# A change to a kernel

A Trainium2 kernel in Tile for eight cores. Each change is traced through the code before it is run; then its result is given, and at the end why.

## The inputs

From the reference program:

~~~python
D_MODEL = 1024
BATCH = 1
SEQ = 512
DEPTH = 1
MEM_LEN = 256
MOBA_HEADS = 8
MOBA_HEAD_DIM = 64
MOBA_BLOCK = 256
MOBA_TOPK = 3
FOX_HEADS = 8
FOX_HEAD_DIM = 64
MEM_HEADS = 4
MEM_HEAD_DIM = 128
Q_BLOCK = 128
ROPE_THETA = 500000.0
ROPE_FRACTION_DIV = 4
N_BRANCHES = 3
D_FF = ((-((-8 * D_MODEL) // 3)) + 255) // 256 * 256
NORM_EPS = 1e-6
MOBA_WIDTH = MOBA_HEADS * MOBA_HEAD_DIM
FOX_WIDTH = FOX_HEADS * FOX_HEAD_DIM
MEM_WIDTH = MEM_HEADS * MEM_HEAD_DIM
IN_SIZES = (MOBA_WIDTH,) * 3 + (FOX_WIDTH,) * 3 + (FOX_HEADS, MEM_WIDTH) + (D_MODEL,) * N_BRANCHES
D_IN = sum(IN_SIZES)
kernel_name = "hybrid_moba_fox_memory_layer"
_drawn_inputs = setup_float32
def setup_float32(seed: int = 0) -> dict:
    key = jax.random.key(0)
    ks = jax.random.split(key, 24)
    L = DEPTH
    def normal(k, shape, scale):
        return jax.random.normal(k, shape, jnp.float32) * scale
    def gain(k, shape):
        return 1.0 + 0.1 * jax.random.normal(k, shape, jnp.float32)
    return {
        "x": normal(ks[0], (BATCH, SEQ, D_MODEL), 1.0),
        "mem": normal(ks[1], (BATCH, MEM_LEN, D_MODEL), 1.0),
        "g_mix": gain(ks[2], (L, D_MODEL)),
        "w_in": normal(ks[3], (L, D_MODEL, D_IN), D_MODEL ** -0.5),
        "b_forget": 4.0 + 0.5 * jax.random.normal(ks[4], (L, FOX_HEADS), jnp.float32),
        "g_q_moba": gain(ks[5], (L, MOBA_HEAD_DIM)),
        "g_k_moba": gain(ks[6], (L, MOBA_HEAD_DIM)),
        "g_q_fox": gain(ks[7], (L, FOX_HEAD_DIM)),
        "g_k_fox": gain(ks[8], (L, FOX_HEAD_DIM)),
        "g_q_mem": gain(ks[9], (L, MEM_HEAD_DIM)),
        "g_k_mem": gain(ks[10], (L, MEM_HEAD_DIM)),
        "g_mem": gain(ks[11], (L, D_MODEL)),
        "w_mem_kv": normal(ks[12], (L, D_MODEL, 2 * MEM_WIDTH), D_MODEL ** -0.5),
        "w_br_moba": normal(ks[13], (L, MOBA_WIDTH, D_MODEL), MOBA_WIDTH ** -0.5),
        "w_br_fox": normal(ks[14], (L, FOX_WIDTH, D_MODEL), FOX_WIDTH ** -0.5),
        "w_br_mem": normal(ks[15], (L, MEM_WIDTH, D_MODEL), MEM_WIDTH ** -0.5),
        "w_out": normal(ks[16], (L, D_MODEL, D_MODEL), D_MODEL ** -0.5),
        "g_ffn": gain(ks[17], (L, D_MODEL)),
        "w_gate": normal(ks[18], (L, D_MODEL, D_FF), D_MODEL ** -0.5),
        "w_up": normal(ks[19], (L, D_MODEL, D_FF), D_MODEL ** -0.5),
        "w_down": normal(ks[20], (L, D_FF, D_MODEL), D_FF ** -0.5),
    }
def setup_float32(seed=0):
    import zlib
    import numpy as np
    out = dict(_drawn_inputs(seed))
    spreads = {}
    factors = {'g_q_moba': 5.983,
     'g_k_moba': 5.891,
     'g_q_fox': 4.584,
     'g_k_fox': 4.977,
     'g_q_mem': 8.0,
     'g_k_mem': 8.0,
     'g_mem': 6.234}
    for name, (base, spread) in spreads.items():
        noise = np.random.default_rng([zlib.crc32(name.encode()), seed]).standard_normal(out[name].shape)
        drawn = base * np.exp(spread * noise) if base else spread * noise
        out[name] = jnp.asarray(drawn.astype(out[name].dtype))
    for name, factor in factors.items():
        out[name] = (out[name] * factor).astype(out[name].dtype)
    return out
def setup_inputs():
    return {k: jnp.asarray(v).astype(jnp.bfloat16) for k, v in setup_float32(0).items()}
~~~

## The kernel

This version passes the check below. Parts that the changes do not touch are left out, as marked.

~~~python
from contextlib import ExitStack
import ml_dtypes
import numpy as np
from concourse import mybir, bass
bf = mybir.dt.bfloat16
f32 = mybir.dt.float32
AF = mybir.ActivationFunctionType
OP = mybir.AluOpType
AX = mybir.AxisListType
G = [list(range(8))]
ALL = ("core_a", "core_b", "hbm")
EPS = 1e-6
def input_shard_spec():
    return {
        "w_br_moba": (None, None, ALL),
        "w_br_fox": (None, None, ALL),
        "w_br_mem": (None, None, ALL),
        "w_out": (None, None, ALL),
        "w_gate": (None, None, ALL),
        "w_up": (None, None, ALL),
        "w_down": (None, ALL, None),
    }
def kernel(tc, ins, outs):
    _body(tc, ins, outs)
def _body(tc, ins, outs):
    nc = tc.nc
    V, S, P, T = nc.vector, nc.scalar, nc.gpsimd, nc.tensor
    x, mem, w = ins["x"], ins["mem"], ins["w_in"]
    out = outs[0]
    S.preload_act_table_set("natural_log_exp_and_others")
    def after(a, *bs):
        for b in bs:
            tc.add_manual_dep(a.ins, b.ins.name, mybir.DependencyInfo(mybir.DependencyClass.NoSync, mybir.DependencyReason.DATA),
# ... lines 34 to 51 left out
    sb = es.enter_context(tc.sbuf_pool(name="sb", bufs=1))
    wk = es.enter_context(tc.sbuf_pool(name="wk", bufs=2))
    w1 = es.enter_context(tc.sbuf_pool(name="w1", bufs=1))
    banks = [es.enter_context(tc.psum_pool(name=f"bank{i}", bufs=1)) for i in range(8)]
    def bank(i, shape, dt=f32):
        return banks[i].tile(shape, dt, name=f"b{i}", tag="b")
    yall = [sb.tile([128, 8, 256], bf, name=f"yall{c}") for c in range(2)]
    ycall = sb.tile([128, 8, 256], bf, name="ycall")
    mall = [sb.tile([128, 8, 128], bf, name=f"ma{c}") for c in range(4)]
# ... lines 61 to 67 stand in the diff
        r = left.pop(0)
        inc = cc.remote_dma_broadcast_einops(dst, src, remote_sem=r, **{kind: pat})
        cc.wait_inc(r, inc, acquire=[dst])
    idt = sb.tile([128, 128], bf, name="idt")
    S.dma_start(out=idt[:], in_=cbd[:, 0:128])
    cbt = sb.tile([128, 4, 128], bf, name="cbt")
# ... lines 74 to 80 stand in the diff
    wmv = sb.tile([128, 8, 128], bf, name="wmv")
    wc = sb.tile([128, 8, 128], bf, name="wc")
    def cols(src, o, n):
# ... lines 84 to 91 stand in the diff
    pid = nc.sync.partition_id()
    pidv = nc.vector.partition_id()
    h2 = pid // 2
    for b in range(2):
        if b == 1:
            nc.sync.dma_start(out=wq[0][:, :, 192:193], in_=cols(w, pid + 3072, 1))
        for j in range(3):
            nc.sync.dma_start(out=wq[1 - b][:, :, j * 64:j * 64 + 64],
                              in_=cols(w, pid * 64 + (b * 3 + j) * 512, 64))
    bfo = sb.tile([128, 1], bf, name="bfo")
    nc.sync.dma_start(out=bfo[:], in_=ins["b_forget"][0:1, bass.ds(pid, 1)].to_broadcast([128, 1]))
    cft = sb.tile([128, 2, 4, 16], f32, name="cft")
    nc.sync.dma_start(out=cft[:].rearrange("p a b c -> p (a b c)"), in_=cfd[:, :])
    grope = sb.tile([128, 2, 16], bf, name="grope")
    nc.sync.dma_start(out=grope[:, 0, :], in_=ins["g_q_moba"][0:1, 0:16].to_broadcast([128, 16]))
# ... lines 107 to 114 stand in the diff
    nc.sync.dma_start(out=gmemb[:, 0, :], in_=ins["g_q_mem"][0:1, :].to_broadcast([128, 128]))
    nc.sync.dma_start(out=gmemb[:, 1, :], in_=ins["g_k_mem"][0:1, :].to_broadcast([128, 128]))
    nc.sync.dma_start(out=wmv[:], in_=cols(ins["w_mem_kv"], h2 * 128 + 512, 128))
    grA = sb.tile([16, 128], bf, name="grA")
    S.dma_start(out=grA[0:8, :], in_=ins["g_mix"][0].rearrange("(k p) -> k p", p=128))
    S.dma_start(out=grA[8:16, :], in_=ins["g_mem"][0].rearrange("(k p) -> k p", p=128))
    grB = sb.tile([10, 128], bf, name="grB")
    P.dma_start(out=grB[0:1, 64:128], in_=ins["g_q_moba"][0:1, :])
    P.dma_start(out=grB[0:1, 0:64], in_=ins["g_q_fox"][0:1, :])
    P.dma_start(out=grB[1:2, 64:128], in_=ins["g_k_moba"][0:1, :])
    P.dma_start(out=grB[1:2, 0:64], in_=ins["g_k_fox"][0:1, :])
    P.dma_start(out=grB[2:10, :], in_=ins["g_ffn"][0].rearrange("(k p) -> k p", p=128))
    wg = sb.tile([128, 8, 384], bf, name="wg")
    for b in range(3):
# ... lines 129 to 145 stand in the diff
    with tc.manual_schedule():
        wz = sb.tile([128, 512], bf, name="wz")
        V.memset(wz[:], 0.0)
        ones = sb.tile([128, 1], bf, name="ones")
        V.memset(ones[:], 1.0)
        sel = sb.tile([33, 128], bf, name="sel")
        V.memset(sel[:], 0.0)
# ... lines 153 to 159 left out
        V.memset(epst[:], EPS)
        one1 = sb.tile([128, 1], f32, name="one1")
        V.memset(one1[:], 1.0)
        def warm(n):
            d = bank(7, [128, 512])
            for _ in range(n):
                T.matmul(d[:], lhsT=wz[:, 0:128], rhs=wz[:], start=True, stop=True)
        own = sb.tile([128, 1], bf, name="own")
        V.tensor_copy(own[:], wz[:, bass.ds(pidv % 2, 1)])
        warm(6)
        gT = sb.tile([128, 26], f32, name="gT")
        gqk = sb.tile([128, 128], f32, name="gqk")
        ropeC = sb.tile([128, 4, 2, 16], f32, name="ropeC")
        ropeS = sb.tile([128, 4, 2, 16], f32, name="ropeS")
        gqc = sb.tile([128, 1], f32, name="gqc")
# ... lines 175 to 181 stand in the diff
        def rstat_eps(i, n):
            V.tensor_scalar(stat[:, i:i + n, 2], stat[:, i:i + n, 0], EPS / 1024, EPS * EPS, OP.mult, OP.add)
        def rstat(i, n, eps=True):
            if eps:
                rstat_eps(i, n)
            S.activation(stat[:, i:i + n, 1], stat[:, i:i + n, 0], AF.Ln, bias=epst[:], scale=1.0 / 1024)
            S.activation(stat[:, i:i + n, 1], stat[:, i:i + n, 1], AF.Exp, scale=-0.5)
        tps = {}
        fillers = []
        def gap():
            if fillers:
                fillers.pop(0)()
        def transp(key, src, b):
            tps[key] = tp = bank(b, [128, 8, 128], bf)
            for k in range(8):
                T.transpose(tp[:, k, :], src[:, k * 128:k * 128 + 128], idb)
# ... lines 198 to 203 left out
        def heads(pj):
            return pj[:, 0:512].rearrange("p (b c) -> p b c", b=2)
        class Pair:
            def __init__(self, p):
                self.p = p
                self.pj = [None, None]
            def proj(self, i, b):
                if self.pj[i] is None:
                    self.pj[i] = bank(2 * self.p + i, [128, 512])
                n = 193 - b
                for k in range(8):
                    T.matmul(self.pj[i][:, 256 * b:256 * b + n], lhsT=xT[:, 2 * self.p + i, k, :], rhs=wq[b][:, k, 0:n],
                             start=(k == 0), stop=(k == 7))
            def norm_sq(self, i):
                if i == 0:
                    self.sq = w1.tile([128, 2, 4, 64], f32, name="sqq")
                S.activation(self.sq[:, i].rearrange("p (b s) d -> p b (s d)", b=2), heads(self.pj[i])[:, :, 0:128], AF.Square)
            def norm_ss(self):
                p, pj = self.p, self.pj
                ps = slice(2 * p, 2 * p + 2)
                ss = wk.tile([128, 2, 4], f32, name="ss")
                V.tensor_reduce(ss[:].rearrange("p t a -> p (t a)"), self.sq[:].rearrange("p t a d -> p (t a) d"), axis=AX.X, op=OP.add)
                gap()
                V.scalar_tensor_tensor(ss[:], ss[:], 1.0 / 64, stat[:, ps, 2].unsqueeze(2).to_broadcast([128, 2, 4]), OP.mult, OP.add)
                self.sc = wk.tile([128, 2, 4], f32, name="sc")
                S.activation(self.sc[:], ss[:], AF.Ln)
                S.activation(self.sc[:], self.sc[:], AF.Exp, scale=-0.5)
            def forget(self, mid=None):
                p, pj = self.p, self.pj
                ps = slice(2 * p, 2 * p + 2)
                self.z = wk.tile([128, 2], f32, name="z")
                self.fa = wk.tile([128, 2], f32, name="fa")
                for i in range(2):
                    V.scalar_tensor_tensor(self.z[:, i:i + 1], pj[i][:, 192:193], stat[:, 2 * p + i, 1:2], bfo[:], OP.mult, OP.add)
                if mid is not None:
                    mid()
                gap()
                V.scalar_tensor_tensor(self.fa[:], self.z[:], -1.0, self.z[:], OP.mult, OP.min)
                S.activation(self.fa[:], self.fa[:], AF.Exp)
                S.activation(self.fa[:], self.fa[:], AF.Ln, bias=one1[:])
            def scale(self):
                p, pj, sc = self.p, self.pj, self.sc
                self.qk = qk = wk.tile([128, 2, 2, 2, 64], bf, name="qk")
                for i in range(2):
                    V.tensor_tensor(qk[:, i].rearrange("p s b d -> p b s d"),
                                    heads(pj[i])[:, :, 0:128].rearrange("p b (s d) -> p b s d", s=2),
                                    sc[:, i].rearrange("p (b s) -> p b s", b=2).unsqueeze(3).to_broadcast([128, 2, 2, 64]), OP.mult)
                ra = w1.tile([128, 2, 2, 2, 16], f32, name="ra")
                xr = qk[:, :, :, 1, 0:16]
                gap()
                V.tensor_tensor(ra[:, 0], xr, ropeC[:, 2 * p:2 * p + 2], OP.mult)
# ... lines 255 to 265 left out
            def vals(self):
                for i in range(2):
                    S.activation(vv[2 * self.p + i][:], heads(self.pj[i])[:, :, 128:192], AF.Copy, scale=stat[:, 2 * self.p + i, 1:2])
            def turn(self, bk, bq):
                p, qk = self.p, self.qk
                tk, tq = bank(bk, [128, 2, 128], bf), bank(bq, [128, 2, 128], bf)
                for s, d in ((1, tk), (0, tq)):
                    for i in range(2):
                        T.transpose(d[:, i, :], qk[:, i, s].rearrange("p b d -> p (b d)"), idb)
                V.tensor_scalar(kT[:, 2 * p:2 * p + 2, :], tk[:], gkc[:], None, OP.mult)
                S.activation(qT[p][:], tq[:], AF.Copy, scale=gqc[:])
# ... lines 277 to 302 left out
        class Attn:
            def __init__(self, t, *bs, pr=None):
                self.t, self.n, self.bs = t, 128 * (t + 1), bs
                self.nm = w1.tile([128, 2], f32, name=f"nm{t}")
                self.rs = w1.tile([128, 2], f32, name=f"rs{t}")
                self.pr = sb.tile([128, 2, 128 * (t + 1)], bf, name=f"pr{t}") if pr is None else pr
                self.s = [None, None]
            def scores(self, part=False):
                t, n = self.t, self.n
                self.s = [bank(b, [128, n])[:] for b in self.bs]
                for h in (1, 0):
                    T.matmul(self.s[h], lhsT=qT[t // 2][h * 64:h * 64 + 64, t % 2, :],
                             rhs=kT[h * 64:h * 64 + 64, 0:t + 1, :].rearrange("p a b -> p (a b)"), start=True, stop=False)
                for h in (1, 0):
                    T.matmul(self.s[h][:, n - 128:n], lhsT=idb, rhs=msk, start=False, stop=(h == 1))
                if not part:
                    self.scores_b()
            def scores_b(self):
                T.matmul(self.s[0], lhsT=sel[:], rhs=cka[:, 0:self.n], start=False, stop=True)
            def top(self, hs=(1, 0)):
                for h in hs:
                    V.tensor_reduce(self.nm[:, h:h + 1], self.s[h], axis=AX.X, op=OP.max, negate=True)
            def exp(self, hs=(1, 0)):
                for h in hs:
                    S.activation(self.pr[:, h, :], self.s[h], AF.Exp, bias=self.nm[:, h:h + 1], accum_out=self.rs[:, h:h + 1])
# ... lines 328 to 330 left out
            def diag(self, E):
                self.dg = sb.tile([128, 2, 128], bf, name=f"dg{self.t}")
                for h in (1, 0):
                    if E is S:
                        S.activation(self.dg[:, h, :], idb, AF.Copy, scale=self.ri[:, h:h + 1])
                    else:
                        V.tensor_scalar(self.dg[:, h, :], idb, self.ri[:, h:h + 1], None, OP.mult)
            def turn(self, *bs):
                t = self.t
                self.pt = [None, None]
                if len(bs) == 1:
                    self.one = bank(bs[0], [128, 2, t + 1, 128])
                    self.pt = [self.one[:, 0], self.one[:, 1]]
                else:
                    self.one = None
                    self.pt = [bank(b, [128, t + 1, 128])[:] for b in bs]
                for h in (1, 0):
                    for j in range(t + 1):
                        T.matmul(self.pt[h][:, j, :], lhsT=self.pr[:, h, j * 128:j * 128 + 128], rhs=self.dg[:, h, :], start=True, stop=True)
            def evac(self, act=True):
                p = sb.tile([128, 2, self.t + 1, 128], bf, name=f"ptb{self.t}")
                self.pts = [p[:, 0], p[:, 1]]
                if self.one is not None:
                    (S.copy if act else V.tensor_copy)(p[:], self.one[:])
                else:
                    q = sb.tile([128, self.t + 1, 128], bf, name=f"pta{self.t}")
                    self.pts[1] = q[:]
                    (S.copy if act else V.tensor_copy)(q[:], self.pt[1])
                    S.copy(p[:, 0], self.pt[0])
            def pv(self, b):
                t = self.t
                self.y = y = bank(b, [128, 128])
                for h in (1, 0):
                    for j in range(t + 1):
                        T.matmul(y[h * 64:h * 64 + 64, :], lhsT=vv[j][:, h, :], rhs=self.pts[h][:, j], start=(j == 0), stop=(j == t))
            def done(self):
# ... lines 367 to 369 left out
                bcast(yall[t // 2][:, :, ts], ymf[t // 2][:, ts], "R p f -> S p R f")
        wkl = sb.tile([128, 8, 128], bf, name="wkl")
        wcl = sb.tile([128, 8, 128], bf, name="wcl")
        wkh = sb.tile([128, 8, 128], bf, name="wkh")
        wch = sb.tile([128, 8, 128], bf, name="wch")
        xhT = sb.tile([128, 2, 8, 128], bf, name="xhT")
        ftmp = [sb.tile([128, 8, 128], f32, name=f"ftmp{i}") for i in range(2)]
        def fold1(src, go, tmp):
            P.tensor_tensor(tmp[:], src[:], gT[:, go:go + 8].unsqueeze(2).to_broadcast([128, 8, 128]), OP.mult)
        def fold2(tmp, hi, lo):
# ... lines 380 to 453 stand in the diff
                V.reciprocal(ri[:], self.rs[:])
                gap()
                self.dg = w1.tile([128, 2, 128], bf, name="dgm")
                for t in range(2):
                    V.tensor_scalar(self.dg[:, t, :], idb, ri[:, t:t + 1], None, OP.mult)
            def pturn(self, b):
                self.pt = pt = bank(b, [128, 2, 256])
                for t in range(2):
                    for j in range(2):
                        T.matmul(pt[:, j, t * 128:t * 128 + 128], lhsT=self.pr[:, t, j * 128:j * 128 + 128], rhs=self.dg[:, t, :],
                                 start=True, stop=True)
            def pevac(self):
                self.pts = w1.tile([128, 2, 256], bf, name="ptsm")
                V.tensor_copy(self.pts[:], self.pt[:])
# ... lines 468 to 474 stand in the diff
        gas = {}
        def rows_r(b):
            rbp = bank(b, [128, 512])
            for t in range(4):
                T.matmul(rbp[:, t * 128:t * 128 + 128], lhsT=rb[:, t:t + 1].to_broadcast([128, 128]), rhs=idb, start=True, stop=True)
            return lambda: S.copy(rbc[:], rbp[:])
        def fold_wg(b):
            P.tensor_tensor(wg[:, :, b * 128:b * 128 + 128], wg[:, :, b * 128:b * 128 + 128],
                            gT[:, 0:8].unsqueeze(2).to_broadcast([128, 8, 128]), OP.mult)
        pefill = []
        complete = set()
        def pgap(n=1):
            for _ in range(n):
                if pefill:
                    pefill.pop(0)()
        def gate(b, c, bk):
            def mm(k):
                if k == 0:
                    gas[b, c] = bk[:, b % 2] if b < 2 else bk[:]
                if k == 7:
                    complete.add((b, c))
                T.matmul(gas[b, c], lhsT=wg[:, k, b * 128:b * 128 + 128], rhs=xT[:, 2 * c:2 * c + 2, k, :], start=(k == 0), stop=(k == 7))
            pefill.extend([lambda k=k: mm(k) for k in range(8)])
        def gate_mul(b, c):
            while (b, c) not in complete:
                pgap()
            gs = w1.tile([128, 256], bf, name=f"gs{b}{c}")
            V.tensor_tensor(gs[:], gas[b, c], rbc[:, 256 * c:256 * c + 256], OP.mult)
            gas[b, c] = gs
        def gate_act(b, c):
            S.activation(th[c][:, b, :], gas[b, c][:], AF.Tanh, scale=0.5)
        mms, zs, zcs = {}, {}, {}
        def branch(c, b0, b1):
            z = [bank(b0, [128, 256]), bank(b1, [128, 256])]
            for r in range(8):
                for h in range(2):
                    T.matmul(z[h][:], lhsT=wbr[h * 64:h * 64 + 64, r, :], rhs=yall[c][h * 64:h * 64 + 64, r, :],
                             start=(r == 0), stop=(r == 7))
            zs[c] = z
        def branch_mul(c):
            z = zs[c]
            mm = [wk.tile([128, 256], bf, name=f"mm{b}") for b in range(3)]
            V.scalar_tensor_tensor(mm[0][:], th[c][:, 0, :], 1.0, z[1][:], OP.add, OP.mult)
            V.scalar_tensor_tensor(mm[1][:], th[c][:, 1, :], 1.0, z[0][:], OP.add, OP.mult)
            V.tensor_tensor(mm[2][:], mm[0][:], mm[1][:], OP.add)
# ... lines 520 to 522 left out
        st = [dict() for _ in range(4)]
        r2 = [sb.tile([128, 1], f32, name=f"r2{rt}") for rt in range(4)]
        x2o = [sb.tile([128, 128], bf, name=f"x2o{c}") for c in range(4)]
        def merge(c, b):
            zc = bank(b, [128, 2, 128])
            for t in range(2):
                for r in range(4):
                    T.matmul(zc[:, t, :], lhsT=wbc[:, r, :], rhs=ycall[:, 2 * r + c, t * 128:t * 128 + 128], start=(r == 0), stop=(r == 3))
                zcs[2 * c + t] = zc[:, t, :]
        def merge_mul(rt):
            c, t = rt // 2, rt % 2
            m2 = wk.tile([128, 128], bf, name="m2")
            V.scalar_tensor_tensor(m2[:], th[c][:, 2, t * 128:t * 128 + 128], 1.0, zcs[rt], OP.add, OP.mult)
            mg = sb.tile([128, 128], bf, name=f"mg{rt}")
            V.tensor_tensor(mg[:], m2[:], mms[c][:, t * 128:t * 128 + 128], OP.add)
            bcast(mall[rt][:], mg[:], "R p f -> S p R f")
        def proj_out(rt, b):
            xp = bank(b, [128, 128])
            for r in range(8):
                T.matmul(xp[:], lhsT=wo[:, r, :], rhs=mall[rt][:, r, :], start=(r == 0), stop=(r == 7))
            V.scalar_tensor_tensor(x2o[rt][:], xp[:], 0.5, xoT[:, rt, :], OP.mult, OP.add)
            bcast(x2all[rt][:], x2o[rt][:], "R p f -> S p R f")
        def sq2(rt):
            st[rt]["sq"] = sq = wk.tile([128, 8, 128], bf, name="sq2")
            V.tensor_tensor(sq[:], x2all[rt][:], x2all[rt][:], OP.mult)
        def sums(rt, b):
            sq = st[rt]["sq"]
            ssp = bank(b, [128, 1])
            for k in range(8):
                T.matmul(ssp[:], lhsT=sq[:, k, :], rhs=ones[:], start=(k == 0), stop=(k == 7))
            rr = r2[rt][:]
            V.tensor_scalar(rr, ssp[:], 1.0 / 1024, EPS, OP.mult, OP.add)
            P.tensor_tensor(rr, rr, halfp[:], OP.pow)
        def up(rt, i, b, mid=None):
            st[rt][i] = gu = bank(b, [128, 352])
            for k in range(8):
                if k == 6 and mid is not None:
# ... lines 560 to 567 left out
        def turn(rt, b):
            act = st[rt]["act"]
            ta = bank(b, [128, 3, 128], bf)
            for i, (o, n) in enumerate(FF):
                T.transpose(ta[0:n, i, :], act[:, o:o + n], idb)
            st[rt]["aT"] = aT = wk.tile([128, 3, 128], bf, name="aT")
            S.copy(aT[:, 0:2, :], ta[:, 0:2, :])
            S.copy(aT[0:96, 2, :], ta[0:96, 2, :])
# ... lines 576 to 615 left out
        def fin_own(rt, b):
            fo = bank(b, [128, 128])
            T.matmul(fo[:], lhsT=x2o[rt][:], rhs=idb, start=True, stop=True)
            S.copy(ftmp[rt][:, 7], fo[:])
        def fin_v(rt):
            d = drs[rt]
            work = ftmp[rt]
            fo_s, t4, t2, t1 = work[:, 7], work[:, 0:4], work[:, 4:6], work[:, 6]
            V.tensor_tensor(t4, d[:, 0:4], d[:, 4:8], OP.add)
            V.tensor_tensor(t2, t4[:, 0:2], t4[:, 2:4], OP.add)
            V.tensor_tensor(t1, t2[:, 0], fo_s, OP.add)
            fs = wk.tile([128, 128], bf, name=f"fs{rt}")
            V.tensor_tensor(fs[:], t1, t2[:, 1], OP.add)
            bcast(fas[rt][:], fs[:], "R p f -> S p R f")
            nc.sync.dma_start(out=out[0, rt * 128:rt * 128 + 128, :], in_=fas[rt][:].rearrange("p a b -> p (a b)"))
        def fin(rt, b):
            fo = bank(b, [128, 128])
            T.matmul(fo[:], lhsT=x2o[rt][:], rhs=idb, start=True, stop=False)
            for r in range(8):
                T.matmul(fo[:], lhsT=idb, rhs=drs[rt][:, r, :], start=False, stop=(r == 7))
            fs = wk.tile([128, 128], bf, name="fs")
            V.tensor_copy(fs[:], fo[:])
            bcast(fas[rt][:], fs[:], "R p f -> S p R f")
            nc.sync.dma_start(out=out[0, rt * 128:rt * 128 + 128, :], in_=fas[rt][:].rearrange("p a b -> p (a b)"))
        transp("x0", xs[0], 4)
        stats(0, xs[0][:])
        gps = bank(6, [128, 16], bf)
        T.transpose(gps[:], grA[:], idb[0:16, 0:16])
        transp("x1", xs[1], 5)
        transp("x2", xs[2], 3)
        V.tensor_copy(xT[:, 0], tps["x0"][:])
        V.tensor_copy(gT[:, 0:16], gps[:])
        stats(1, xs[1][:])
        S.copy(xT[:, 1], tps["x1"][:])
        S.copy(xT[:, 2], tps["x2"][:])
        rstat(0, 2)
        stats(2, xs[2][:])
        warm(7)
        gX = [sb.tile([128, 8, 128], bf, name=f"gX{i}") for i in range(2)]
        for i in range(2):
            P.tensor_copy(gX[i][:], gT[:, 8 * i:8 * i + 8].unsqueeze(2).to_broadcast([128, 8, 128]))
        pa, pb = Pair(0), Pair(1)
        def fold_wq(b, c0, c1, ks=slice(0, 8)):
            n = ks.stop - ks.start
            V.tensor_tensor(wq[b][:, ks, c0:c1], wq[b][:, ks, c0:c1],
                            gT[:, ks].unsqueeze(2).to_broadcast([128, n, c1 - c0]), OP.mult)
# ... lines 662 to 665 left out
        pa.proj(0, 1)
        pa.proj(1, 1)
        pb.proj(0, 1)
        fold_wq(0, 192, 193)
        for j in range(3):
            V.tensor_tensor(wq[0][:, :, j * 64:j * 64 + 64], wq[0][:, :, j * 64:j * 64 + 64], gX[0][:, :, 0:64], OP.mult)
        pa.proj(0, 0)
        pa.norm_sq(0)
        pa.proj(1, 0)
        gps2 = bank(7, [128, 10], bf)
        T.transpose(gps2[:], grB[:], idb[0:10, 0:10])
        pa.norm_sq(1)
        for i in range(2):
            for tab, k in ((ropeC, 0), (ropeS, 1)):
                V.tensor_tensor(tab[:, :, i, :], cft[:, k, :, :], grope[:, i, :].unsqueeze(1).to_broadcast([128, 4, 16]), OP.mult)
        fold1(wmk, 8, ftmp[0])
        V.tensor_tensor(wkh[:], wmk[:], gX[1][:], OP.mult)
        pb.proj(0, 0)
        stats(3, xs[3][:])
        pa.norm_ss()
        V.tensor_copy(gT[:, 16:26], gps2[:])
        V.tensor_scalar(gqc[:], gT[:, 16:17], 0.125, None, OP.mult)
        V.tensor_copy(gkc[:], gT[:, 17:18])
        V.memset(gqc[64:80, :], 0.125)
# ... lines 690 to 779 stand in the diff
        a1.top((1,))
        m.top(0)
        a1.top((0,))
        m.neg(0)
        m.top(1)
        a1.exp((1,))
        a0.turn(0)
        a0.evac()
        m.exp(0)
        m.neg(1)
# ... lines 790 to 804 stand in the diff
        m.pturn(1)
        gate(2, 0, bank(0, [128, 256]))
        pgap(3)
        a2.exp((1,))
        gate_mul(0, 0)
        a1.pv(3)
        a1.done()
        m.pevac()
        a3.scores()
        pgap(1)
        m.out(1)
# ... lines 816 to 823 stand in the diff
        gate_mul(2, 0)
        a2.inv()
        a2.diag(V)
        for b in range(3):
            gate_act(b, 0)
        a3.exp((1,))
        branch(0, 3, 4)
        branch_mul(0)
        a3.top((0,))
        a3.exp((0,))
        a2.turn(5, 1)
        a2.evac()
# ... lines 836 to 841 stand in the diff
        pgap(11)
        a2.pv(3)
        a3.inv()
        a3.diag(V)
        a2.done()
        V.tensor_copy(xoT[:], xT[:, :, bass.ds(pidv, 1), :].rearrange("p t o c -> p t (o c)"))
        a3.turn(2, 6)
        a3.evac()
        pgap(5)
# ... lines 851 to 858 left out
        gate(2, 1, bank(1, [128, 256]))
        pgap(8)
# ... lines 861 to 881 left out
        turn(0, 1)
# ... lines 883 to 888 left out
        turn(1, 1)
# ... lines 890 to 897 left out
        up(3, 0, 2, mid=lambda: turn(2, 1))
# ... lines 899 to 902 left out
        down(2, 3, 0, mid=lambda: turn(3, 5))
# ... lines 904 to 907 left out
~~~

## The check

Each version is built for the chip and then run in the instruction-level simulator with its race detector on. The run must end, and the outputs must be finite and agree with the reference within bounds. A version can fail by a data race, a semaphore race, a deadlock, NaN or inf, wrong values, a read of memory that it has not written, or a refusal by the build. The simulator fills memory that was never written with NaN and refuses most reads of bytes that still belong to an earlier tile. Tile gives a tile its slot at its first write; tiles of one tag take their slots in the order in which the code first writes them, while other ready work may be reordered; a deadlock over slots is found when the kernel is built.

## Change 1, to the kernel above

~~~diff
--- before.py
+++ after.py
@@ -61,7 +61,8 @@
     x2all = [sb.tile([128, 8, 128], bf, name=f"xa{c}") for c in range(4)]
     drs = [sb.tile([128, 8, 128], bf, name=f"dr{rt}") for rt in range(4)]
     fas = [sb.tile([128, 8, 128], bf, name=f"fa{rt}") for rt in range(4)]
-    every = [*yall, *yall, drs[3], fas[3], ycall, *mall, *x2all, *drs, *fas]
+    kvall = sb.tile([128, 8, 384], bf, name="kvall")
+    every = [kvall, *yall, *yall, drs[3], fas[3], ycall, *mall, *x2all, *drs, *fas]
     cc = es.enter_context(tc.collective(replica_groups=G, shared_outs=[e[:] for e in every], sems=len(every)))
     left = list(cc.sems)
     def bcast(dst, src, pat, kind="repeat"):
@@ -74,7 +75,7 @@
     idb, tri, triones, msk, id2 = idt[:], cbt[:, 0, :], cbt[:, 0:2, :], cbt[:, 2, :], cbt[:, 3, :]
     m1 = cbt[:, 1, :]
     xs = [sb.tile([128, 1024], bf, name=f"xs{t}") for t in range(4)]
-    ms = [sb.tile([128, 1024], bf, name=f"ms{t}") for t in range(2)]
+    ms = sb.tile([128, 1024], bf, name="ms")
     wq = [sb.tile([128, 8, 194 - 2 * b], bf, name=f"wq{b}") for b in range(2)]
     V.memset(wq[0][:, :, 193:194], 0.0)
     wmk = sb.tile([128, 8, 128], bf, name="wmk")
@@ -84,8 +85,6 @@
         return src[0, :, bass.ds(o, n)].rearrange("(k p) c -> p k c", p=128)
     def load_x(t):
         nc.sync.dma_start(out=xs[t][:], in_=x[0, 128 * t:128 * t + 128, :])
-    def load_m(t):
-        nc.sync.dma_start(out=ms[t][:], in_=mem[0, 128 * t:128 * t + 128, :])
     load_x(0)
     load_x(1)
     load_x(2)
@@ -107,8 +106,7 @@
     nc.sync.dma_start(out=grope[:, 1, :], in_=ins["g_k_moba"][0:1, 0:16].to_broadcast([128, 16]))
     nc.sync.dma_start(out=wmk[:], in_=cols(ins["w_mem_kv"], h2 * 128, 128))
     load_x(3)
-    load_m(0)
-    load_m(1)
+    nc.sync.dma_start(out=ms[:], in_=mem[0, bass.ds((pid % 2) * 128, 128), :])
     nc.sync.dma_start(out=wc[:], in_=cols(w, h2 * 128 + 3080, 128))
     nc.sync.dma_start(out=cbt[:].rearrange("p a b -> p (a b)"), in_=cbd[:, 128:640])
     gmemb = sb.tile([128, 2, 128], bf, name="gmemb")
@@ -129,17 +127,19 @@
         nc.sync.dma_start(out=wg[:, :, b * 128:b * 128 + 128],
                           in_=w[0, :, bass.ds(pid * 128 + 3592 + 1024 * b, 128)].rearrange("(k p) c -> p k c", p=128))
     wbr = sb.tile([128, 8, 128], bf, name="wbr")
-    nc.sync.dma_start(out=wbr[64:128], in_=ins["w_br_moba"][0].rearrange("(r d) c -> d r c", d=64))
-    nc.sync.dma_start(out=wbr[0:64], in_=ins["w_br_fox"][0].rearrange("(r d) c -> d r c", d=64))
     wbc = sb.tile([128, 4, 128], bf, name="wbc")
-    nc.sync.dma_start(out=wbc[:], in_=ins["w_br_mem"][0].rearrange("(r d) c -> d r c", d=128))
     xoT = sb.tile([128, 4, 128], bf, name="xoT")
     wo = sb.tile([128, 8, 128], bf, name="wo")
-    nc.sync.dma_start(out=wo[:], in_=ins["w_out"][0].rearrange("(r d) c -> d r c", d=128))
     wgu = sb.tile([128, 2, 8, 352], bf, name="wgu")
-    nc.sync.dma_start(out=wgu[:, 0], in_=ins["w_gate"][0].rearrange("(k p) c -> p k c", p=128))
-    nc.sync.dma_start(out=wgu[:, 1], in_=ins["w_up"][0].rearrange("(k p) c -> p k c", p=128))
     wdn = sb.tile([128, 3, 1024], bf, name="wdn")
+    def load_late():
+        nc.sync.dma_start(out=wgu[:, 0], in_=ins["w_gate"][0].rearrange("(k p) c -> p k c", p=128))
+        nc.sync.dma_start(out=wbr[64:128], in_=ins["w_br_moba"][0].rearrange("(r d) c -> d r c", d=64))
+        nc.sync.dma_start(out=wbr[0:64], in_=ins["w_br_fox"][0].rearrange("(r d) c -> d r c", d=64))
+        nc.sync.dma_start(out=wbc[:], in_=ins["w_br_mem"][0].rearrange("(r d) c -> d r c", d=128))
+        nc.sync.dma_start(out=wo[:], in_=ins["w_out"][0].rearrange("(r d) c -> d r c", d=128))
+    def load_up():
+        nc.sync.dma_start(out=wgu[:, 1], in_=ins["w_up"][0].rearrange("(k p) c -> p k c", p=128))
     def load_wdn():
         nc.sync.dma_start(out=wdn[:, 0:2, :], in_=ins["w_down"][0, 0:256, :].rearrange("(k p) c -> p k c", p=128))
         nc.sync.dma_start(out=wdn[0:96, 2, :], in_=ins["w_down"][0, 256:352, :])
@@ -175,7 +175,7 @@
         gkc = sb.tile([128, 1], f32, name="gkc")
         stat = sb.tile([128, 8, 3], f32, name="stat")
         xT = sb.tile([128, 4, 8, 128], bf, name="xT")
-        mT = sb.tile([128, 2, 8, 128], bf, name="mT")
+        mT = sb.tile([128, 1, 8, 128], bf, name="mT")
         def stats(i, src):
             sq = w1.tile([128, 1024], bf, name="sqj")
             S.activation(sq[:], src, AF.Square, accum_out=stat[:, i, 0:1])
@@ -380,74 +380,91 @@
             for ks in (slice(0, 4), slice(4, 8)):
                 P.tensor_tensor(lo[:, ks], tmp[:, ks], hi[:, ks], OP.subtract)
         hv = pidv % 2
-        mv = sb.tile([128, 2, 128], bf, name="mv")
+        kv = sb.tile([128, 384], bf, name="kv")
+        kown = sb.tile([128, 2, 384], bf, name="kown")
         yc = sb.tile([128, 256], bf, name="yc")
         class Mem:
             def __init__(self):
-                self.pj, self.hi, self.lo, self.ss, self.sc, self.th, self.tl, self.t2, self.tt = [[None, None] for _ in range(9)]
-                for g in range(2):
-                    self.hi[g], self.lo[g] = [sb.tile([128, 2, 128], bf, name=f"hl{n}{g}") for n in "ab"]
+                self.pj = [None, None]
+                self.kl = sb.tile([128, 2, 128], bf, name="kl")
+                self.hi, self.lo = [sb.tile([128, 2, 128], bf, name=f"hl{n}") for n in "ab"]
             def proj(self, g, b, i, lo, ks=range(8)):
                 if self.pj[g] is None:
-                    self.pj[g] = bank(b, [128, 2, 128])
+                    self.pj[g] = bank(b, [128, 1 + g, 128])
                 src, hl = ((mT, (wkh, wkl)), (xhT, (wch, wcl)))[g]
                 for k in ks:
                     T.matmul(self.pj[g][:, i, :], lhsT=src[:, i, k, :], rhs=hl[lo][:, k, :], start=(k == 0 and not lo), stop=(k == 7 and lo == 1))
-            def projv(self, b, i):
-                if i == 0:
-                    self.pvv = bank(b, [128, 2, 128])
+            def projv(self, b):
+                self.pvv = bank(b, [128, 128])
                 for k in range(8):
-                    T.matmul(self.pvv[:, i, :], lhsT=mT[:, i, k, :], rhs=wmv[:, k, :], start=(k == 0), stop=(k == 7))
+                    T.matmul(self.pvv[:], lhsT=mT[:, 0, k, :], rhs=wmv[:, k, :], start=(k == 0), stop=(k == 7))
             def vals(self):
-                for i in range(2):
-                    S.activation(mv[:, i], self.pvv[:, i], AF.Copy, scale=stat[:, 4 + i, 1:2])
-            def norm_sq(self, g):
-                if g == 0:
-                    self.sq = w1.tile([128, 2, 2, 128], f32, name="sqm")
-                S.activation(self.sq[:, g], self.pj[g][:], AF.Square)
+                S.activation(kv[:, 256:384], self.pvv[:], AF.Copy, scale=self.ksc[:, 1:2])
+            def knorm_sq(self):
+                self.ksq = w1.tile([128, 128], f32, name="ksq")
+                self.kss = w1.tile([128, 2], f32, name="kss")
+                S.activation(self.ksq[:], self.pj[0][:, 0], AF.Square, accum_out=self.kss[:, 0:1])
+            def knorm_eps(self):
+                rstat_eps(4, 1)
+                V.tensor_scalar(self.kss[:, 1:2], stat[:, 4, 0:1], 1.0 / 1024, EPS, OP.mult, OP.add)
+            def knorm(self):
+                V.scalar_tensor_tensor(self.kss[:, 0:1], self.kss[:, 0:1], 1.0 / 128, stat[:, 4, 2:3], OP.mult, OP.add)
+                self.ksc = w1.tile([128, 2], f32, name="ksc")
+                S.activation(self.ksc[:], self.kss[:], AF.Ln)
+                S.activation(self.ksc[:], self.ksc[:], AF.Exp, scale=-0.5)
+            def kfin(self):
+                kf = self.ksq
+                V.scalar_tensor_tensor(self.kl[:, 0], self.pj[0][:, 0], self.ksc[:, 0:1], gqk[:], OP.mult, OP.mult)
+                V.scalar_tensor_tensor(kf[:], self.pj[0][:, 0], self.ksc[:, 0:1], gqk[:], OP.mult, OP.mult)
+                gap()
+                V.tensor_tensor(self.kl[:, 1], kf[:], self.kl[:, 0], OP.subtract)
+            def kturn(self, b):
+                self.ktt = bank(b, [128, 2, 128], bf)
+                for j in range(2):
+                    T.transpose(self.ktt[:, j], self.kl[:, j], idb)
+            def kevac(self):
+                V.tensor_copy(kv[:, 0:256].rearrange("p (a b) -> p a b", a=2), self.ktt[:])
+                bcast(kvall[:], kv[:], "R p f -> S p R f")
+            def kget(self):
+                V.tensor_copy(kown[:], kvall[:, bass.ds((pidv // 2) * 2, 2), :])
+            def norm_sq(self):
+                self.sq = w1.tile([128, 2, 128], f32, name="sqm")
+                S.activation(self.sq[:], self.pj[1][:], AF.Square)
             def norm_ss(self):
-                ss = wk.tile([128, 4], f32, name="ssm")
-                V.tensor_reduce(ss[:], self.sq[:].rearrange("p g i d -> p (g i) d"), axis=AX.X, op=OP.add)
-                V.scalar_tensor_tensor(ss[:], ss[:], 1.0 / 128, stat[:, 4:8, 2], OP.mult, OP.add)
-                sc = wk.tile([128, 4], f32, name="scm")
-                S.activation(sc[:], ss[:], AF.Ln)
-                S.activation(sc[:], sc[:], AF.Exp, scale=-0.5)
-                self.sc = [sc[:, 0:2], sc[:, 2:4]]
-            def kfin(self):
-                kf = w1.tile([128, 2, 128], f32, name="kf")
-                for i in range(2):
-                    V.scalar_tensor_tensor(kf[:, i], self.pj[0][:, i], self.sc[0][:, i:i + 1], gqk[:], OP.mult, OP.mult)
-                self.pj[0] = kf
-            def high(self, g):
-                S.copy(self.hi[g][:], self.pj[g][:])
-            def low(self, g):
-                V.tensor_tensor(self.lo[g][:], self.pj[g][:], self.hi[g][:], OP.subtract)
-            def turn(self, g, b, mid=None):
-                self.tt[g] = bank(b, [128, 2, 2, 128], bf)
-                for j, s_ in enumerate((self.hi[g], self.lo[g])):
-                    if j and mid is not None:
-                        mid()
+                ss = wk.tile([128, 2], f32, name="ssm")
+                V.tensor_reduce(ss[:], self.sq[:], axis=AX.X, op=OP.add)
+                gap()
+                V.scalar_tensor_tensor(ss[:], ss[:], 1.0 / 128, stat[:, 5:7, 2], OP.mult, OP.add)
+                self.sc = w1.tile([128, 2], f32, name="scm")
+                S.activation(self.sc[:], ss[:], AF.Ln)
+                S.activation(self.sc[:], self.sc[:], AF.Exp, scale=-0.5)
+            def high(self):
+                S.copy(self.hi[:], self.pj[1][:])
+            def low(self):
+                V.tensor_tensor(self.lo[:], self.pj[1][:], self.hi[:], OP.subtract)
+            def turn(self, b):
+                self.tt = bank(b, [128, 2, 2, 128], bf)
+                for j, s_ in enumerate((self.hi, self.lo)):
                     for i in range(2):
-                        T.transpose(self.tt[g][:, j, i, :], s_[:, i, :], idb)
-            def evac(self, g):
-                t2 = sb.tile([128, 2, 2, 128], bf, name=f"hlt{g}")
-                V.tensor_copy(t2[:], self.tt[g][:])
-                self.th[g], self.tl[g] = t2[:, 0], t2[:, 1]
+                        T.transpose(self.tt[:, j, i, :], s_[:, i, :], idb)
+            def evac(self):
+                t2 = sb.tile([128, 2, 2, 128], bf, name="hlt")
+                V.tensor_copy(t2[:], self.tt[:])
+                self.qh, self.ql = t2[:, 0], t2[:, 1]
             def scores(self, b, t):
                 if t == 0:
                     self.s = [None, None]
                     self.mx, self.nm, self.rs = [w1.tile([128, 2], f32, name=f"{n}m") for n in ("mx", "nm", "rs")]
                     self.pr = w1.tile([128, 2, 256], bf, name="prm")
                 self.s[t] = s = bank(b, [128, 256])
-                (kh, qh), (kl, ql) = self.th, self.tl
-                for n, (q, k) in enumerate(((qh, kh), (qh, kl), (ql, kh))):
-                    T.matmul(s[:], lhsT=q[:, t, :], rhs=k.rearrange("p a b -> p (a b)"), start=(n == 0), stop=(n == 2))
+                for n, (q, k) in enumerate(((self.qh, 0), (self.qh, 1), (self.ql, 0))):
+                    T.matmul(s[:], lhsT=q[:, t, :], rhs=kown[:, :, k * 128:k * 128 + 128], start=(n == 0), stop=(n == 2))
             def top(self, t):
                 V.tensor_reduce(self.mx[:, t:t + 1], self.s[t][:], axis=AX.X, op=OP.max)
             def neg(self, t):
-                V.scalar_tensor_tensor(self.nm[:, t:t + 1], self.mx[:, t:t + 1], -1.0, self.sc[1][:, t:t + 1], OP.mult, OP.mult)
+                V.scalar_tensor_tensor(self.nm[:, t:t + 1], self.mx[:, t:t + 1], -1.0, self.sc[:, t:t + 1], OP.mult, OP.mult)
             def exp(self, t):
-                S.activation(self.pr[:, t], self.s[t][:], AF.Exp, bias=self.nm[:, t:t + 1], scale=self.sc[1][:, t:t + 1],
+                S.activation(self.pr[:, t], self.s[t][:], AF.Exp, bias=self.nm[:, t:t + 1], scale=self.sc[:, t:t + 1],
                              accum_out=self.rs[:, t:t + 1])
             def diag(self):
                 ri = wk.tile([128, 2], f32, name="ri")
@@ -468,7 +485,7 @@
             def out(self, b):
                 self.y = y = bank(b, [128, 256])
                 for j in range(2):
-                    T.matmul(y[:], lhsT=mv[:, j], rhs=self.pts[:, j, :], start=(j == 0), stop=(j == 1))
+                    T.matmul(y[:], lhsT=kown[:, j, 256:384], rhs=self.pts[:, j, :], start=(j == 0), stop=(j == 1))
         rb = sb.tile([128, 4], bf, name="rb")
         rbc = sb.tile([128, 512], f32, name="rbc")
         th = [sb.tile([128, 3, 256], bf, name=f"th{c}") for c in range(2)]
@@ -690,90 +707,88 @@
         V.memset(gkc[64:80, :], 1.0)
         transp("x3", xs[3], 5)
         V.tensor_copy(xT[:, 3], tps["x3"][:])
-        transp("m0", ms[0], 6)
-        transp("m1", ms[1], 4)
-        S.copy(mT[:, 0], tps["m0"][:])
-        fillers += [lambda: V.tensor_copy(mT[:, 1], tps["m1"][:])]
+        transp("m", ms, 6)
+        fillers += [lambda: V.tensor_copy(mT[:, 0], tps["m"][:])]
         fillers += [lambda: V.tensor_tensor(wch[:], wc[:], gX[0][:], OP.mult)]
         pa.scale()
         fold2(ftmp[0], wkh, wkl)
+        stats(4, ms[:])
         pa.vals()
         rstat(2, 2)
         pb.norm_sq(0)
         pb.proj(1, 1)
         pb.proj(1, 0)
         pb.norm_sq(1)
-        stats(4, ms[0][:])
         pa.forget()
+        V.tensor_tensor(wmv[:], wmv[:], gX[1][:], OP.mult)
         pb.norm_ss()
-        for i in range(2):
-            V.tensor_copy(xhT[:, i:i + 1], xT[:, bass.ds(hv * 2 + i, 1)])
         m = Mem()
         m.proj(0, 5, 0, 0)
         m.proj(0, 5, 0, 1)
+        m.knorm_sq()
+        m.knorm_eps()
         pa.turn(4, 6)
-        m.proj(0, 5, 1, 0)
-        m.proj(0, 5, 1, 1)
+        m.knorm()
+        V.tensor_scalar(gqk[:], gmemb[:, 0, :], 128 ** -0.5, None, OP.mult)
+        V.tensor_tensor(gqk[:], gqk[:], gmemb[:, 1, :], OP.mult)
+        for i in range(2):
+            V.tensor_copy(xhT[:, i:i + 1], xT[:, bass.ds(hv * 2 + i, 1)])
+        m.projv(0)
+        fillers += [lambda: V.tensor_copy(rb[:], stat[:, 0:4, 1])]
+        m.kfin()
+        m.vals()
         pa.lf()
         fold1(wc, 0, ftmp[1])
         fold2(ftmp[1], wch, wcl)
-        fold_wg(0)
-        fold_wg(1)
-        fold1(wmv, 8, wmv)
-        fold_wg(2)
+        for b in range(3):
+            fold_wg(b)
         for i in range(2):
             for k in (0, 4):
                 P.tensor_tensor(wgu[:, i, k:k + 4, :], wgu[:, i, k:k + 4, :],
                                 gT[:, 18 + k:22 + k].unsqueeze(2).to_broadcast([128, 4, 352]), OP.mult)
         m.proj(1, 1, 0, 0)
+        m.kturn(5)
+        m.kevac()
+        V.memset(wgu[0:1, 0, 0, 0:1], 0.0)
+        load_late()
         m.proj(1, 1, 0, 1, range(0, 4))
         pa.cums(7)
         m.proj(1, 1, 0, 1, range(4, 8))
         m.proj(1, 1, 1, 0)
-        V.tensor_copy(rb[:], stat[:, 0:4, 1])
         S_rbc = rows_r(4)
-        stats(5, ms[1][:])
         pa.cums_hi()
         a0, a1, a2, a3 = Attn(0, 4, 0), Attn(1, 3, 6), Attn(2, 4, 5), Attn(3, 6, 2, pr=gX[1][:].rearrange("p (h a) b -> p h (a b)", h=2))
         pb.scale()
         pa.cums_lo()
-        m.norm_sq(0)
         S_rbc()
         m.proj(1, 1, 1, 1)
-        V.scalar_tensor_tensor(gqk[:], gmemb[:, 0, :], 128 ** -0.5, gmemb[:, 1, :], OP.mult, OP.mult)
-        m.norm_sq(1)
+        m.norm_sq()
         pb.turn(6, 7)
         pb.forget(pb.vals)
         a0.scores()
-        m.high(1)
-        rstat_eps(4, 2)
-        V.tensor_copy(stat[:, 6:8, 2], stat[:, bass.ds(hv * 2, 2), 2])
+        m.high()
+        V.tensor_copy(stat[:, 5:7, 2], stat[:, bass.ds(hv * 2, 2), 2])
         m.norm_ss()
         pb.lf()
-        m.low(1)
+        m.low()
         g01 = bank(7, [128, 2, 256])
         gate(0, 0, g01)
         gate(1, 0, g01)
         pgap(10)
         pgap(2)
-        m.turn(1, 6)
+        m.turn(6)
         pb.cums(2)
         pgap(1)
-        m.kfin()
-        m.high(0)
         a0.top()
-        m.low(0)
-        m.evac(1)
-        m.turn(0, 5, lambda: pgap(2))
-        pgap(1)
+        m.evac()
+        pgap(3)
         a0.exp()
         a1.scores(True)
         pb.cums_hi()
         a0.inv()
-        m.evac(0)
+        m.kget()
         pb.cums_lo()
         a0.diag(S)
-        rstat(4, 2, False)
         m.scores(1, 0)
         a1.scores_b()
         m.scores(2, 1)
@@ -790,15 +805,12 @@
         a1.exp((0,))
         m.exp(1)
         a2.scores()
-        m.projv(0, 0)
-        m.projv(0, 1)
         a2.top((1,))
         a1.inv()
         a1.diag(V)
         a0.pv(3)
         m.diag()
         a1.turn(6)
-        m.vals()
         a1.evac()
         a0.done()
         a2.top((0,))
@@ -816,8 +828,8 @@
         a3.top((1,))
         V.tensor_copy(yc[:], m.y[:])
         bcast(ycall[:], yc[:], "R p f -> S p R f")
-        V.memset(wdn[0:1, 0, 0:1], 0.0)
-        load_wdn()
+        V.memset(wgu[0:1, 1, 0, 0:1], 0.0)
+        load_up()
         a2.exp((0,))
         pre = S.preload_act_table_set("exp_and_others")
         gate_mul(1, 0)
@@ -836,6 +848,8 @@
         merge(0, 0)
         merge_mul(0)
         merge_mul(1)
+        V.memset(wdn[0:1, 0, 0:1], 0.0)
+        load_wdn()
         g11 = bank(7, [128, 2, 256])
         gate(0, 1, g11)
         gate(1, 1, g11)
~~~

### Trace

1. The hunks in diff order.
 - `every` gains `kvall` [128,8,384], and `sems=len(every)` grows by one.
 - `ms` becomes one [128,1024] tile.
 - `load_m` goes; one load takes the core's half of `mem` at `(pid % 2) * 128`.
 - The loads of `wbr`, `wbc`, `wo` and `wgu` leave the head for `load_late` and `load_up`.
 - `mT` shrinks to one block.
 - `Mem` is rewritten: `kv`, `kown`, `kl`, `ksq`, `kss`, `ksc`, `kturn`, `kevac`, `kget`.
 - `out` reads `kown`.
 - The main sequence is reordered over banks 0, 1, 5 and 6, with new fillers and `load_late()`.
 - `projv` moves to bank 0, and `m.vals` moves earlier.
 - `load_up()` replaces `load_wdn()`, which moves after `merge_mul(1)`.

2. Semaphores: is there one for the new broadcast? `bcast(kvall[:], kv[:], ...)` takes one `left.pop(0)`, and the list has one more entry. The pop takes any semaphore, so position does not bind it to a buffer. `cc.wait_inc(r, inc, acquire=[dst])` acquires `kvall` before `kget`.

3. Gather geometry: core p sends K and V of head p//2, memory half p%2. `kget` copies `bass.ds((pidv // 2) * 2, 2)`: core 0 takes slots 0 and 1, core 3 takes 2 and 3, core 7 takes 6 and 7, all below 8. `kown[:, j]` is then half j of the core's own head. Columns 0:128 are K high transposed, 128:256 K low, 256:384 V. `scores` uses `k * 128` for k in 0, 1, and its rhs [128,2,128] is 256 columns, matching `bank(b, [128, 256])`. `out` contracts 128 tokens in each of two halves. The shapes agree.

4. K normalisation: `kss[:, 0]` becomes ss/128 plus `stat[:, 4, 2]`, and the latter is written by `rstat_eps(4, 1)` inside `knorm_eps`, ahead of `knorm`. `kss[:, 1]` is sum/1024 + EPS. One Ln and one Exp at -0.5 give both reciprocal roots. `ksc[:, 1]` scales V and `ksc[:, 0]` scales K; the input is `stats(4, ms[:])`, printed earlier. `gqk` is written by two VectorE operations before `m.kfin()`. `kfin` takes a single PSUM input per operation, as the Trainium skill requires of VectorE. `kf = self.ksq` reuses scratch that nobody reads after the Square. The algebra holds.

5. Query statistics: `stat[:, 5:7, 2]` is written by `V.tensor_copy(stat[:, 5:7, 2], stat[:, bass.ds(hv * 2, 2), 2])` before `norm_ss` reads it. `self.sc` is two wide and `neg` and `exp` index t in 0, 1. No stale index remains.

6. Banks: does `projv(0)` meet a live tile? Bank 0 held `pa.pj[0]`; `pa.scale`, `pa.vals` and `pa.forget` all precede it. `m.vals()` reads `pvv` before `a0.scores()` asks for bank 0. In bank 5, `kturn(5)` follows `kfin`, the last reader of `pj[0]`; `kevac` frees it long before `a2`. In bank 6, `tps["m"]` must be copied out before `pa.turn(4, 6)`.

7. Fillers: `mT` then `wch` are queued. Printed gaps stand in `pa.scale`, `pa.forget` and `pb.norm_ss`, so with an empty queue both are issued before `m.proj(0, 5, 0, 0)`. The `rb` copy is popped by the gap in `m.kfin()`, ahead of `rows_r(4)`. Fillers possibly queued in the omitted lines cannot be counted.

8. `wmv`: the fold is now `V.tensor_tensor(wmv[:], wmv[:], gX[1][:], OP.mult)`, before `m.projv(0)`. `gX[1]` is overwritten only later, as `a3.pr`. The source was loaded at the head by `cols(ins["w_mem_kv"], h2 * 128 + 512, 128)`, an unchanged line.

9. Moved loads: who writes each weight before its first read? `wbr` and `wbc` are first read in `branch` and `merge`, and `wo` in `proj_out`; all are called after `load_late()`. `wdn` is loaded after `merge_mul(1)`; its printed consumer `down` comes later.

10. `wgu` remains. Its head loads `nc.sync.dma_start(out=wgu[:, 0], ...)` and `out=wgu[:, 1]` are deleted. The main sequence keeps, unchanged and before any load call:
 `P.tensor_tensor(wgu[:, i, k:k + 4, :], wgu[:, i, k:k + 4, :], gT[:, 18 + k:22 + k]...)`.
 Only after it come `m.proj(1, 1, 0, 0)`, `m.kturn(5)`, `m.kevac()`, `V.memset(wgu[0:1, 0, 0, 0:1], 0.0)` and `load_late()`.

11. By hand, the fold's four trips: i=0, k=0 reads `wgu[:, 0, 0:4]`; i=0, k=4 reads `wgu[:, 0, 4:8]`; i=1 reads `wgu[:, 1, 0:4]` and then `[:, 1, 4:8]`. No printed line has written any of these bytes when the first trip is issued. Could the dependency tracking turn the order round? A read recorded before the write makes the DMA wait for the fold (write after read), never the fold for the DMA. The one-element memset also follows and covers one value. So every schedule reads unwritten memory.

12. Consequence if the read were let through: the unwritten bytes are NaN, GPSIMD multiplies them and writes NaN back into `wgu`. `load_late` and `load_up` later overwrite all of it with raw weights, so the `g_ffn` gain would be lost from both `w_gate` and `w_up`: wrong values at the end. The unwritten read comes first in time.

13. `load_up()` after its memset of `wgu[0:1, 1, 0, 0:1]` has no fold after it in the printed lines either, which confirms that the fold was left at its old place. The omitted lines before the fold hold no visible `wgu` write.

14. Ranking: the gather, the normalisation, the banks and the semaphore count hold in the printed lines. The GPSIMD fold of `wgu` ahead of both of its loads is certain on every schedule and is met first. The forecast is a read of never-written memory, with NaN on the way or lost gains as the lesser readings.

Verdict before the run: it reads memory that it has not written, or goes out of bounds (chance of passing: 3 in 100).

### Result

The version read memory that it had not written, or went out of bounds.

~~~text
concourse.bass_interp.WorkerFailure: Worker process crashed during simulation: 1 (exit code 1), 2 (exit code 1), 3 (exit code 1), 4 (exit code 1), 5 (exit code 1), 6 (exit code 1), 7 (exit code 1), 8 (exit code 1)
Worker 1 raised RuntimeError: Attempt to read data for sbuf tensor wgu_214 (id: 49) accessed memory that's uninitialized
(The other workers' errors are in this exception's `raised`, and on stderr.)
~~~

## Trying a fix

Step 10 found it: `wgu_214` in the message is `wgu`, read by the GPSIMD fold before `load_late()` and `load_up()`. Each half needs its fold after its own load; both deferred loads can stay. Worker 1 raised it; all eight crashed.

~~~diff
--- before.py
+++ after.py
@@ -743,5 +743,5 @@
         for b in range(3):
             fold_wg(b)
-        for i in range(2):
+        def fold_wgu(i):
             for k in (0, 4):
                 P.tensor_tensor(wgu[:, i, k:k + 4, :], wgu[:, i, k:k + 4, :],
@@ -752,4 +752,5 @@
         V.memset(wgu[0:1, 0, 0, 0:1], 0.0)
         load_late()
+        fold_wgu(0)
         m.proj(1, 1, 0, 1, range(0, 4))
         pa.cums(7)
@@ -831,4 +832,5 @@
         V.memset(wgu[0:1, 1, 0, 0:1], 0.0)
         load_up()
+        fold_wgu(1)
         a2.exp((0,))
         pre = S.preload_act_table_set("exp_and_others")
~~~

Each fold now follows the load of all its bytes, and `gT[:, 18:26]` is written earlier, so the gain is applied once. No tile or semaphore is added. GPSIMD waits for loads that depend only on earlier VectorE work, so no cycle appears in the printed lines. The remaining risk is a second fault behind the first, in the new gather or in left-out readers. Chance of passing: 77 in 100.

The patched version passed the check.

The run confirms that folding each half of `wgu` after its own load passes; it was not run on a chip. The patch cures the fault with no more order than the data needs, and keeps both deferred loads. It gives up the fold's early place: later GPSIMD work now queues behind folds that wait for those loads. By the code's order both folds could also stand after `load_up()`, but that was not run. The two placements of the patch were tested only together.

## Why change 1 failed

Dependencies follow the order in which the code issues the accesses, so a read issued before a load never waits for it; this comes from the language. That the read is then refused is the simulator's rule on unwritten memory. Before the change the two loads stood at the head, ahead of the fold. On a chip, by the code's order and not run, the raw weights would overwrite the folded bytes, and the `g_ffn` gain would be lost.

The trace in hindsight. The forecast was right. Step 10 decided it by setting the unchanged fold against the deleted loads, and step 11 ran its four trips. The lost gains of step 12 were not run.

Step 1 is false in "reordered over banks 0, 1, 5 and 6": the changed lines with bank numbers use 0, 5 and 6, bank 4 loses `transp("m1", ms[1], 4)`, and no changed line names bank 1. It is also false in "`projv` moves to bank 0": the deleted calls `m.projv(0, 0)` and `m.projv(0, 1)` already passed bank 0, so only the place in the sequence moves.

Step 9 rests partly on left-out lines: no call of `proj_out` is printed, so its place after `load_late()` is assumed. Step 7 says openly that it leaves unseen fillers uncounted.

The patched version leaves the gather, normalisation and bank lines of steps 2 to 8 as the change wrote them, and it passed, so no second fault lay behind the first in this check.

To carry over. When a load is moved later in a Tile kernel, list every operation that reads its destination, the in-place ones as well as the final consumers, and check that each one is still traced after the load.
